# A change to a kernel

A Trainium2 kernel in Tile. Each change is traced through the code before it is run; then its result is given, and at the end why.

## The inputs

From the reference program:

~~~python
D_MODEL = 1024
BATCH = 1
SEQ = 256
DEPTH = 2
D_MIX = D_MODEL
D_FF = 2816
NSA_HEADS = 8
NSA_KV_GROUPS = 2
NSA_HEAD_DIM = 64
NSA_GROUP_SIZE = NSA_HEADS // NSA_KV_GROUPS
NSA_OUT = NSA_HEADS * NSA_HEAD_DIM
NSA_KV_DIM = NSA_KV_GROUPS * NSA_HEAD_DIM
CMP_BLOCK = 32
CMP_STRIDE = 16
SLC_BLOCK = 64
SLC_TOPK = 8
WINDOW = 512
Q_BLOCK = 128
POOL_WINDOWS = (2, 4, 8, 16)
POOL_GROUPS = 4
POOL_GROUP_DIM = 64
POOL_DIM = POOL_GROUPS * POOL_GROUP_DIM
GLA_HEADS = 4
GLA_KEY_DIM = 32
GLA_VAL_DIM = 64
GLA_GATE_RANK = 16
GLA_TAU = 16.0
GLA_CHUNK = 64
GLA_QK = GLA_HEADS * GLA_KEY_DIM
GLA_OUT = GLA_HEADS * GLA_VAL_DIM
IN_SPLITS = (NSA_OUT, NSA_KV_DIM, NSA_KV_DIM, NSA_KV_DIM, NSA_KV_DIM, NSA_KV_DIM, NSA_KV_DIM,
             3 * NSA_HEADS, POOL_DIM, GLA_QK, GLA_QK, GLA_OUT, GLA_GATE_RANK, GLA_OUT)
D_IN = NSA_OUT + 6 * NSA_KV_DIM + 3 * NSA_HEADS + POOL_DIM + 2 * GLA_QK + 2 * GLA_OUT + GLA_GATE_RANK
ALPHA = (2.0 * DEPTH) ** 0.25
LN_EPS = 1e-5
def setup_inputs(seed: int = 0) -> dict:
    key = jax.random.key(seed)
    ks = jax.random.split(key, 16)
    nrm = lambda k, shape, s: jax.random.normal(k, shape, jnp.float32) * s
    L = DEPTH
    return {
        "x": nrm(ks[0], (BATCH, SEQ, D_MODEL), 1.0),
        "ln_g": 1.0 + nrm(ks[1], (L, 3, D_MODEL), 0.05),
        "ln_b": nrm(ks[2], (L, 3, D_MODEL), 0.01),
        "ffn_wg": nrm(ks[3], (L, 2, D_MODEL, D_FF), D_MODEL ** -0.5),
        "ffn_wu": nrm(ks[4], (L, 2, D_MODEL, D_FF), D_MODEL ** -0.5),
        "ffn_wd": nrm(ks[5], (L, 2, D_FF, D_MODEL), BETA * D_FF ** -0.5),
        "w_in": nrm(ks[6], (L, D_MODEL, D_IN), D_MODEL ** -0.5),
        "w_out": nrm(ks[7], (L, D_MIX, D_MODEL), BETA * D_MIX ** -0.5),
        "cmp_pe": nrm(ks[8], (L, 2, CMP_BLOCK, NSA_HEAD_DIM), 0.1),
        "cmp_w1": nrm(ks[9], (L, 2, CMP_BLOCK * NSA_HEAD_DIM, NSA_HEAD_DIM), (CMP_BLOCK * NSA_HEAD_DIM) ** -0.5),
        "cmp_w2": nrm(ks[10], (L, 2, NSA_HEAD_DIM, NSA_HEAD_DIM), NSA_HEAD_DIM ** -0.5),
        "pool_w": nrm(ks[11], (L, POOL_GROUPS, POOL_GROUP_DIM, POOL_GROUP_DIM), POOL_GROUP_DIM ** -0.5),
        "pool_scale": 1.0 + nrm(ks[12], (L, POOL_DIM), 0.1),
        "gla_wa2": nrm(ks[13], (L, GLA_GATE_RANK, GLA_QK), GLA_GATE_RANK ** -0.5),
        "gla_ba": nrm(ks[14], (L, GLA_QK), 0.1),
        "gla_norm_g": 1.0 + nrm(ks[15], (L, GLA_OUT), 0.05),
    }
def setup_inputs(seed=0):
    import zlib
    import numpy as np
    out = dict(_drawn_inputs(seed))
    spreads = {}
    factors = {'cmp_pe': 5.413, 'gla_wa2': 3.987, 'gla_ba': 8.0, 'gla_norm_g': 7.548}
    for name, (base, spread) in spreads.items():
        noise = np.random.default_rng([zlib.crc32(name.encode()), seed]).standard_normal(out[name].shape)
        drawn = base * np.exp(spread * noise) if base else spread * noise
        out[name] = __import__('jax').numpy.asarray(drawn.astype(out[name].dtype))
    for name, factor in factors.items():
        out[name] = (out[name] * factor).astype(out[name].dtype)
    return out
~~~

## The kernel

This version passes the check below.

~~~python
from contextlib import ExitStack
import numpy as np
import concourse.bass as bass
import concourse.tile as tile
from concourse import mybir
import concourse._compat as _compat
def _warn_once_fixed(msg, *args, **kwargs):
    pass
_compat.warn_once_per_call_stack = _warn_once_fixed
_compat.log.warn_once_per_call_stack = _warn_once_fixed
bass.log.warn_once_per_call_stack = _warn_once_fixed
F32 = mybir.dt.float32
F32R = mybir.dt.float32r
BF16 = mybir.dt.bfloat16
U8 = mybir.dt.uint8
AF = mybir.ActivationFunctionType
ALU = mybir.AluOpType
AX = mybir.AxisListType
L = 2
D = 1024
DFF = 2816
NCH = DFF // 256
ALPHA = (2.0 * L) ** 0.25
LN_EPS = 1e-5
RMS_EPS = 1e-6
BIG = 1e30
GELU_C = 0.7978845608028654
POOL_WINDOWS = (2, 4, 8, 16)
W3 = 296
PLAN = ("S2 1 5 T0 6 a4 7 b4 d0 3 d1 2 a5 4 b5 S6 1 5 T2 6 d2 T4 7 d3 3 d4 2 d5 4 "
        "S8 1 5 T6 6 a10 7 d6 3 b10 2 d7 4 T10").split()
LAST = (10, 8, 9)
WARM = ((7, 512), (4, 128))
WIN_ORDER = (3, 0, 1, 2, 4)
ORDER = ("g0 k0 g1 q0 k1 c v0 a0 a0 a0 a0 q1 v1 a0 r1 a0 a1 a1 r0 a1 a1 a1 a1 a1 a1 a1 a1 s "
         "p0 l0 w0 w0 w0 p1 w0 w1 l1 w1 w0 w1 w1 w1")
TAGS = {
    "b2": (("c0", "c1", "qm"), 4),
    "b1": (("zr", "sq", "pl", "c2", "gr", "kv"), 3),
    "b05": (("c3", "az", "mn", "gaT", "qt", "kt", "kq"), 6),
    "P": (("P",), 4),
    "pT": (("pT",), 3),
}
def build(ctx, tc, d):
    nc = tc.nc
    PE, ACT, DVE, POOL = nc.tensor, nc.scalar, nc.vector, nc.gpsimd
    cst = ctx.enter_context(tc.tile_pool(name="cst", bufs=1))
    wp = ctx.enter_context(tc.tile_pool(name="wp", bufs=1))
    act = ctx.enter_context(tc.tile_pool(name="act", bufs=1))
    mix = ctx.enter_context(tc.tile_pool(name="mix", bufs=2))
    psum = ctx.enter_context(tc.tile_pool(name="psum", bufs=2, space=bass.MemoryType.PSUM))
    X = []
    ACT.preload_act_table_set("silu_and_others")
    ident = cst.tile([128, 128], F32, name="ident")
    nc.sync.dma_start(out=ident, in_=d["ident"])
    def load_x(t, h):
        if h == 0:
            X.append(act.tile([128, D], F32, name=f"x{t}"))
        s = slice(h * 512, (h + 1) * 512)
        nc.sync.dma_start(out=X[t][:, s], in_=d["x"][0, t * 128:(t + 1) * 128, s])
    def const(name, shape, dt=F32):
        c = cst.tile(shape, dt, name=name)
        nc.sync.dma_start(out=c, in_=d[name])
        return c
    cau = cst.tile([128, 256], F32, name="cau")
    POOL.memset(cau[:, 0:128], 0.0)
    glam = cst.tile([128, 128], U8, name="glam")
    K = {}
    def late_constants():
        for nm, shape in (("cmask", [128, 2, 16]), ("mask8", [128, 8]), ("hmask", [128, 4]),
                          ("band", [128, 4, 128]), ("bandp", [128, 2, 4, 16])):
            K[nm] = const(nm, shape)
        nc.sync.dma_start(out=cau[:, 128:256], in_=d["cau"])
        tl = mix.tile([128, 128], F32, name="glamf", tag="b2", bufs=4)
        nc.sync.dma_start(out=tl, in_=d["glam"])
        DVE.tensor_copy(out=glam, in_=tl)
    warmed = []
    last_pe = [None]
    def warm_up():
        for n, w in WARM[len(warmed):][:1]:
            warmed.append(bank("acc", 1) if not warmed else warmed[0])
            for i in range(n):
                last_pe[0] = PE.matmul(warmed[0][:, :w], zw[:, 0:128], zw[:, :w], start=True, stop=True)
    zw = mix.tile([128, 512], BF16, name="zw", tag="b2", bufs=4)
    DVE.memset(zw, 0.0)
    ones = cst.tile([128, 64], F32, name="ones")
    POOL.memset(ones, 1.0)
    mhalf = cst.tile([128, 4], F32, name="mhalf")
    POOL.memset(mhalf, -0.5)
    vbd = []
    ats = []
    for t in range(2):
        vbd.append(cst.tile([128, 2, 2, 64], F32, name=f"vbd{t}"))
        a = cst.tile([128, 4, 128], F32, name=f"at{t}")
        POOL.memset(a, 0.0)
        ats.append(a)
    grep = cst.tile([128, 4, 2, 16], F32, name="grep")
    POOL.memset(grep, 0.0)
    units = []
    def halves(src, w):
        units.append(lambda: [split_half(a, w) for a in src])
    def gate_up(l, f, c, q):
        return [d["wgu"][l, f, c, 2 * q + h] for h in range(2)]
    def seven(l, f, c):
        b11, b12, b21, b22 = [], [], [], []
        def load(to, src, pool, name, tags, bufs):
            for a, tag in zip(src, tags):
                to.append(pool.tile([128, 1024], F32, name=name, tag=tag, bufs=bufs))
                last_dma[0] = nc.sync.dma_start(out=to[-1], in_=a)
        def less(a, b, to):
            for x, y, z in zip(a, b, to):
                DVE.tensor_sub(out=z, in0=x, in1=y)
        def parts(ts):
            return [split_tile(x, 1024) for x in ts]
        def f1():
            load(b11, gate_up(l, f, c, 0), mix, "fa", ("qs0", "qs1"), 1)
            return parts(b11)
        def f5():
            load(b12, gate_up(l, f, c + 1, 0), wp, "fb", ("fb0", "fb1"), 1)
            less(b12, b11, b11)
            return parts(b11)
        def f6():
            load(b22, gate_up(l, f, c + 1, 1), mix, "fc", ("pT", "pT"), 3)
            less(b22, b11, b11)
            return parts(b11)
        def f7():
            less(b22, b12, b12)
            return parts(b12)
        def f2():
            load(b21, gate_up(l, f, c, 1), wp, "raw", ("raw", "raw"), 3)
            r = parts(b21)
            less(b21, b11, b11)
            return r
        return {"1": f1, "5": f5, "6": f6, "7": f7, "2": f2, "3": lambda: parts(b22), "4": lambda: parts(b11)}
    for l in range(L):
        def ffn_units(f):
            def down(c):
                if c >= 0:
                    halves([d["wd"][l, f, (2 * c + h) * 128:(2 * c + h + 1) * 128, :] for h in range(2)], 1024)
            for c in range(2):
                for q in range(2):
                    halves(gate_up(l, f, c, q), 1024)
            for x in PLAN:
                if x[0] == "S":
                    fs = seven(l, f, int(x[1:]))
                elif x[0] in "ab":
                    halves(gate_up(l, f, int(x[1:]), "ab".index(x[0])), 1024)
                elif x[0] == "d":
                    down(int(x[1:]))
                elif x[0] != "T":
                    units.append(fs[x])
            for c in LAST:
                down(c)
        ffn_units(0)
        for c in WIN_ORDER:
            for q in range(2):
                if c == 3:
                    halves([d["win3"][l, 2 * q + h] for h in range(2)], 2 * W3)
                else:
                    halves([d["win"][l, min(c, 3), 2 * q + h] for h in range(2)], 1024)
        for q in range(4):
            halves([d["wout"][l, (2 * q + h) * 128:(2 * q + h + 1) * 128, :] for h in range(2)], 1024)
        ffn_units(1)
    made = []
    last_dma = [None]
    x1_after = []
    def split_tiles():
        return (wp.tile([128, 1024], F32R, name="wh", bufs=8), wp.tile([128, 1024], F32R, name="wl", bufs=8))
    def split_tile(raw, w):
        wh, wl = split_tiles()
        ACT.activation(out=wh[:, :w], in_=raw[:, :w], func=AF.Copy)
        DVE.tensor_sub(out=wl[:, :w], in0=raw[:, :w], in1=wh[:, :w].bitcast(F32))
        return wh, wl
    def split_half(src, w, parts=1, between=None):
        raw = wp.tile([128, 1024], F32, name="raw", bufs=3)
        wh, wl = split_tiles()
        for i in range(parts):
            s = slice(i * w // parts, (i + 1) * w // parts)
            last_dma[0] = nc.sync.dma_start(out=raw[:, s], in_=src[:, s])
            if between:
                between[i]()
            ACT.activation(out=wh[:, s], in_=raw[:, s], func=AF.Copy)
            DVE.tensor_sub(out=wl[:, s], in0=raw[:, s], in1=wh[:, s].bitcast(F32))
        return wh, wl
    def split_weights(n):
        while len(made) < min(n, len(units)):
            made.append(units[len(made)]())
    pos = [0, 0]
    ahead = [1]
    def unit(t):
        u = pos[t]
        pos[t] += 1
        split_weights(u + 1 + ahead[0])
        return made[u]
    def both():
        u = unit(0)
        assert unit(1) is u
        return u
    pinned = [False]
    def pe(ins):
        if pinned[0]:
            tc.keep_in_program_order(ins)
        last_pe[0] = ins
    def mm3(ps, xh, xl, wh, wl, start, stop):
        pe(PE.matmul(ps, xh, wh, start=start, stop=False))
        pe(PE.matmul(ps, xh, wl, start=False, stop=False))
        pe(PE.matmul(ps, xl, wh, start=False, stop=stop))
    def split(hi, lo, src):
        ACT.activation(out=hi, in_=src, func=AF.Copy)
        DVE.tensor_sub(out=lo, in0=src, in1=hi.bitcast(F32))
    class Bank:
        def __init__(self):
            self.first = None
        def mm(self, out, lhsT, rhs):
            if self.first is None:
                self.first = PE.matmul(out, lhsT, rhs, start=True, stop=False, skip_group_check=True)
            else:
                with tc.issue_after(self.first.ins):
                    PE.matmul(out, lhsT, rhs, start=False, stop=True, skip_group_check=True)
    def bank(kind, t):
        return psum.tile([128, 512], F32, name=f"{kind}{t}", bufs=2 if kind == "acc" else 1)
    def transposes(t, srcs, kind="tr"):
        p = bank(kind, t)
        for i, s in enumerate(srcs):
            last_pe[0] = PE.transpose(p[:, i * 128:(i + 1) * 128], s, ident)
        return p
    XT = [None, None]
    def make_xT(t, qs=(0, 1), sums=None):
        if 0 in qs:
            XT[t] = (act.tile([128, 8, 128], F32R, name=f"xh{t}"), act.tile([128, 8, 128], F32R, name=f"xl{t}"))
        xh, xl = XT[t]
        for q in qs:
            p = transposes(t, [X[t][:, (4 * q + i) * 128:(4 * q + i + 1) * 128] for i in range(4)], ("tr", "acc")[q])
            split(xh[:, 4 * q:4 * q + 4, :], xl[:, 4 * q:4 * q + 4, :], p.rearrange("p (a b) -> p a b", a=4))
            if sums is not None:
                if (t, q) != (1, 1):
                    f = sums[t, q] = mix.tile([128, 512], F32, name=f"a{t}{q}", tag=("c40", "c41", "at011")[2 * t + q], bufs=1)
                    ACT.activation(out=f, in_=p, func=AF.Copy)
                else:
                    f = sums["s"] = mix.tile([128, 512], F32, name="s1", tag="vblk", bufs=1)
                    DVE.tensor_add(out=f, in0=p, in1=sums[1, 0])
    def make_sums(sums):
        s1, a11, a12, a21 = sums["s"], sums[0, 0], sums[0, 1], sums[1, 0]
        big = cst.tile([128, 2, 2, 4, 128], F32R, name="sb", tag="s_w1")
        def parts(f, i):
            tl = cst.tile([128, 2, 4, 128], F32R, name=f"sa{i}", tag=("ksh", "ksl")[i]) if i < 2 else big[:, i - 2]
            split(tl[:, 0], tl[:, 1], f.rearrange("p (a b) -> p a b", a=4))
            return tl[:, 0], tl[:, 1]
        yield parts(s1, 0)
        DVE.tensor_sub(out=s1, in0=s1, in1=a11)
        yield parts(s1, 1)
        DVE.tensor_sub(out=a21, in0=a11, in1=a21)
        yield parts(a21, 2)
        DVE.tensor_sub(out=a12, in0=a12, in1=s1)
        yield parts(a12, 3)
    lnp = {}
    def ln_params(l, i):
        if (l, i) not in lnp:
            r = []
            for nm in ("ln_g", "ln_b"):
                tl = act.tile([128, D], F32, name="lnp_" + nm)
                src = d[nm][l, i]
                src = bass.AP(tensor=src.tensor, offset=src.offset, ap=[[0, 128], [1, D]])
                (nc.gpsimd if l + i else nc.sync).dma_start(out=tl, in_=src)
                r.append(tl)
            lnp[l, i] = r
        return lnp[l, i]
    def layer_norm(t, accs, l, i):
        g, b = ln_params(l, i)
        x = X[t]
        st = mix.tile([128, 2, 6], F32, name=f"st{t}", bufs=1)
        for h in range(2):
            s = slice(h * 512, (h + 1) * 512)
            DVE.scalar_tensor_tensor(out=x[:, s], in0=x[:, s], scalar=ALPHA, in1=accs[h], op0=ALU.mult, op1=ALU.add)
            DVE.bn_stats(out=st[:, h, :], in_=x[:, s])
        mv = mix.tile([128, 2], F32, name=f"mv{t}", bufs=1)
        DVE.bn_aggr(out=mv, in_=st)
        ve = mix.tile([128, 2], F32, name=f"ve{t}", bufs=1)
        DVE.tensor_scalar(out=ve[:, 0:1], in0=mv[:, 1:2], scalar1=LN_EPS, scalar2=None, op0=ALU.add)
        POOL.tensor_tensor(out=ve[:, 1:2], in0=ve[:, 0:1], in1=mhalf[:, 0:1], op=ALU.pow)
        for h in range(2):
            s = slice(h * 512, (h + 1) * 512)
            DVE.scalar_tensor_tensor(out=x[:, s], in0=x[:, s], scalar=mv[:, 0:1], in1=g[:, s], op0=ALU.subtract,
                                     op1=ALU.mult)
            DVE.scalar_tensor_tensor(out=x[:, s], in0=x[:, s], scalar=ve[:, 1:2], in1=b[:, s], op0=ALU.mult,
                                     op1=ALU.add)
            if (l, i) == (L - 1, 2):
                nc.sync.dma_start(out=d["out"][0, t * 128:(t + 1) * 128, s], in_=x[:, s])
    class Ffn:
        def __init__(self, l, i, sums):
            self.l, self.i, self.sums = l, i, sums
            self.ps, self.hh, self.h = {}, {}, {}
            self.accs = [[], []]
            self.cc = 0
            self.free = [("g", 0), ("g", 1), ("tr", 0), ("tr", 1)]
        def bank(self):
            which = self.free.pop(0)
            return which, bank(*which)
        def glu(self, t, c, q):
            xh, xl = XT[t]
            if q == 0:
                self.ps[t] = self.bank() if c else (None, bank("acc", t))
            which, ps = self.ps[t]
            u = unit(t)
            for h in range(2):
                wh, wl = u[h]
                for kk in range(2):
                    k = 4 * q + 2 * h + kk
                    s = slice(kk * 512, kk * 512 + 512)
                    mm3(ps, xh[:, k, :], xl[:, k, :], wh[:, s], wl[:, s], k == 0, k == 7)
                    x1_after.append(last_pe[0])
            if q == 0:
                return
            if c % 2 == 0:
                hh = cst.tile([128, 2, 256], F32, name=f"hh{t}", tag=("zA", "zB")[t])
                self.hh[t, c // 2] = [hh[:, 0], hh[:, 1]]
            with tc.high_priority():
                sg = act.tile([128, 256], F32, name="sg", bufs=2)
                ACT.activation(out=sg, in_=ps[:, 0:256], func=AF.Silu)
                DVE.scalar_tensor_tensor(out=self.hh[t, c // 2][c % 2], in0=sg, scalar=0.5, in1=ps[:, 256:512],
                                         op0=ALU.mult, op1=ALU.mult)
            if which:
                self.free.append(which)
        def product(self, ps, x, first=True):
            xh, xl = x
            u = both()
            for h in range(2):
                wh, wl = u[h]
                for kk in range(2):
                    k = 2 * h + kk
                    s = slice(kk * 512, kk * 512 + 512)
                    for n, (a, w) in enumerate(((xh, wh), (xh, wl), (xl, wh))):
                        pe(PE.matmul(ps, a[:, k, :], w[:, s], start=first and k == 0 and n == 0, stop=k == 3 and n == 2,
                                     skip_group_check=True))
        def plan(self):
            a = [[tuple(p[:, 4 * q:4 * q + 4] for p in XT[t]) for q in range(2)] for t in range(2)]
            left = {"1": a[0][0], "2": a[0][1], "4": a[1][1]}
            sums = make_sums(self.sums)
            left["5"] = next(sums)
            def f32():
                self.cc += 1
                return mix.tile([128, 512], F32, name="cc", tag=("cc", "c40", "c41", "at011", "vblk")[self.cc % 5], bufs=1)
            def copy(b):
                r = f32()
                ACT.activation(out=r, in_=b, func=AF.Copy)
                return r
            for x in PLAN:
                if x[0] == "S":
                    c = int(x[1:])
                    (w1, b1), (w5, b5) = self.bank(), self.bank()
                    if not m0 and c == 8:
                        with tc.issue_after(last_dma[0].ins):
                            late_constants()
                            m0.append(Mix(0))
                            ln_params(0, 0)
                elif x[0] in "abTd":
                    for t in range(2):
                        if x[0] == "T":
                            self.h_T(t, int(x[1:]) // 2)
                        elif x[0] == "d":
                            self.down(t, int(x[1:]))
                        else:
                            self.glu(t, int(x[1:]), "ab".index(x[0]))
                    continue
                else:
                    if x in "673" and x not in left:
                        left[x] = next(sums)
                    self.product(b1 if x in "1674" else b5, left[x], x in "152")
                with tc.high_priority():
                    if x == "1":
                        c11 = copy(b1)
                    elif x == "6":
                        u = copy(b1)
                    elif x == "7":
                        c22 = copy(b1)
                        DVE.tensor_add(out=c22, in0=b5, in1=c22)
                        self.gated(1, c + 1, c22)
                    elif x == "3":
                        DVE.tensor_add(out=u, in0=b5, in1=u)
                        self.gated(0, c + 1, u)
                    elif x == "2":
                        DVE.tensor_add(out=c11, in0=b5, in1=c11)
                        self.gated(0, c, c11)
                        self.free.append(w5)
                    elif x == "4":
                        self.gated(1, c, b1, f32())
                        self.free.append(w1)
        def gated(self, t, c, x, to=None):
            if to is None:
                to = x
            ACT.activation(out=to[:, 0:256], in_=x[:, 0:256], func=AF.Silu)
            DVE.scalar_tensor_tensor(out=to[:, 0:256], in0=to[:, 0:256], scalar=0.5, in1=x[:, 256:512], op0=ALU.mult,
                                     op1=ALU.mult)
            self.hh.setdefault((t, c // 2), [None, None])[c % 2] = to
        def h_T(self, t, g):
            src = self.hh.pop((t, g))
            if 2 * g == NCH - 1:
                src = src[:1]
            n = 2 * len(src)
            which, p = self.bank()
            for i, x in enumerate(x[:, j * 128:(j + 1) * 128] for x in src for j in range(2)):
                pe(PE.transpose(p[:, i * 128:(i + 1) * 128], x, ident))
            with tc.high_priority():
                hi = mix.tile([128, 4, 128], F32R, name="hi", tag="P", bufs=4)
                lo = mix.tile([128, 4, 128], F32R, name="lo", tag="b2", bufs=4)
                split(hi[:, 0:n], lo[:, 0:n], p[:, 0:128 * n].rearrange("p (a b) -> p a b", a=n))
            self.h[t, g] = (hi, lo)
            self.free.append(which)
        def down(self, t, c):
            accs = self.accs[t]
            if c == 0:
                accs.extend([bank("acc", t), bank("acc", t)])
            u = unit(t)
            hi, lo = self.h[t, c // 2]
            order = [(kk, h) for kk in range(2) for h in range(2)]
            if c == LAST[-1]:
                order.sort(key=lambda o: o[1])
            for kk, h in order:
                wh, wl = u[kk]
                s = slice(h * 512, h * 512 + 512)
                k = 2 * (c % 2) + kk
                mm3(accs[h], hi[:, k, :], lo[:, k, :], wh[:, s], wl[:, s],
                    c == 0 and kk == 0, c == LAST[-1] and kk == 1)
        def middle(self):
            ahead[0] = 3
            pinned[0] = True
            self.plan()
            ahead[0] = 1
            pinned[0] = False
        def end(self, t, sums):
            self.h_T(t, 4)
            for c in LAST:
                self.down(t, c)
            layer_norm(t, self.accs[t], self.l, self.i)
            if (self.l, self.i) != (L - 1, 2):
                make_xT(t, sums=sums)
    def layer_small(l):
        s = {}
        q = nc.gpsimd if l else nc.sync
        def ld(nm, shape, src):
            tl = cst.tile(shape, F32, name="s_" + nm)
            q.dma_start(out=tl, in_=src)
            s[nm] = tl
        ld("wa2", [128, 128], d["wa2"][l])
        ld("cols", [128, 3], d["cols"][l])
        ng = d["gla_norm_g"][l]
        ld("ng", [128, 256], bass.AP(tensor=ng.tensor, offset=ng.offset, ap=[[0, 128], [1, 256]]))
        ld("pe", [128, 2, 8, 4], d["pe"][l])
        ld("w1", [128, 16, 128], d["w1"][l])
        ld("w2k", [128, 128], d["w2k"][l])
        ld("w2v", [128, 64], d["w2v"][l])
        ld("pw", [128, 2, 128], d["pw"][l])
        return s
    class Mix:
        def __init__(self, l):
            self.l = l
            self.sm = layer_small(l)
            self.t = [dict(), dict()]
            self.sums = {}
            self.zA = cst.tile([128, 8, 16, 4], F32, name="zA")
            self.zB = cst.tile([128, 8, 16, 4], F32, name="zB")
            self.ksh = cst.tile([128, 2, 2, 256], F32R, name="ksh")
            self.ksl = cst.tile([128, 2, 2, 256], F32R, name="ksl")
    def mt(t, name, shape, dt=F32):
        for tag, (names, n) in TAGS.items():
            if name in names:
                return mix.tile(shape, dt, name=f"{name}{t}", tag=tag, bufs=n)
        return mix.tile(shape, dt, name=f"{name}{t}", bufs=1)
    def win_mm(m, t, n, kind):
        xh, xl = XT[t]
        ps = bank(kind, t)
        for q in range(2):
            u = unit(t)
            for h in range(2):
                wh, wl = u[h]
                for kk in range(2):
                    k = 4 * q + 2 * h + kk
                    s = slice(kk * n, kk * n + n)
                    mm3(ps[:, :n], xh[:, k, :], xl[:, k, :], wh[:, s], wl[:, s], k == 0, k == 7)
        return ps
    def chunk_gates(m, t):
        v, sm = m.t[t], m.sm
        ps = win_mm(m, t, W3, "g")
        grs = v["grs"] = mt(t, "grs", [128, 256])
        c3 = mt(t, "c3", [128, 128])
        ACT.activation(out=c3, in_=ps[:, 168:296], func=AF.Copy)
        if t == 0:
            silu = ACT.activation(out=grs, in_=ps[:, 0:256], func=AF.Silu)
            with tc.issue_after(silu.ins):
                m.table = ACT.preload_act_table_set("natural_log_exp_and_others")
        else:
            gr = mt(t, "gr", [128, 256])
            ACT.activation(out=gr, in_=ps[:, 0:256], func=AF.Copy)
        eg = v["eg"] = mt(t, "eg", [128, 3, 4, 2])
        egf = eg.rearrange("p a b c -> p (a b c)")
        with tc.issue_after(m.table.ins):
            ACT.activation(out=egf, in_=c3[:, 104:128], func=AF.Exp, scale=-1.0)
        DVE.tensor_scalar(out=egf, in0=egf, scalar1=1.0, scalar2=None, op0=ALU.add)
        if t == 1:
            ACT.activation(out=grs, in_=gr, func=AF.Exp, scale=-1.0)
            DVE.tensor_scalar(out=grs, in0=grs, scalar1=1.0, scalar2=None, op0=ALU.add)
            DVE.reciprocal(out=grs, in_=grs)
            POOL.tensor_mul(out=grs, in0=grs, in1=gr)
        POOL.tensor_mul(out=grs, in0=grs, in1=sm["ng"])
        p = transposes(t, [c3])
        gaT = mt(t, "gaT", [128, 128])
        DVE.tensor_copy(out=gaT, in_=p[:, 0:128])
        zp = bank("tr", t)
        PE.matmul(zp[:, 0:128], sm["wa2"], gaT, start=True, stop=True)
        az = mt(t, "az", [128, 128])
        mn = mt(t, "mn", [128, 128])
        ba = sm["cols"][:, 0:1]
        ACT.activation(out=az, in_=zp[:, 0:128], func=AF.Abs, bias=ba)
        DVE.tensor_scalar(out=mn, in0=zp[:, 0:128], scalar1=ba, scalar2=0.0, op0=ALU.add, op1=ALU.min)
        ACT.activation(out=az, in_=az, func=AF.Exp, scale=-1.0)
        ACT.activation(out=az, in_=az, func=AF.Ln, bias=1.0)
        DVE.tensor_sub(out=mn, in0=mn, in1=az)
        bc = mt(t, "bc", [128, 128])
        for c in range(2):
            s = slice(c * 64, c * 64 + 64)
            DVE.tensor_tensor_scan(out=bc[:, s], data0=ones, data1=mn[:, s], initial=0.0, op0=ALU.mult, op1=ALU.add)
        bl = mt(t, "bl", [128, 2])
        DVE.tensor_scalar(out=bl, in0=bc[:, 63:128:64], scalar1=1.0 / 16, scalar2=None, op0=ALU.mult)
        eb = v["eb"] = mt(t, "eb", [128, 128])
        enb = v["enb"] = mt(t, "enb", [128, 128])
        ekh = v["ekh"] = mt(t, "ekh", [128, 128])
        ACT.activation(out=eb, in_=bc, func=AF.Exp, scale=1.0 / 16)
        ACT.activation(out=enb, in_=bc, func=AF.Exp, scale=-1.0 / 16)
        for c in range(2):
            s = slice(c * 64, c * 64 + 64)
            ACT.activation(out=ekh[:, s], in_=bc[:, s], func=AF.Exp, scale=-1.0 / 16, bias=bl[:, c:c + 1])
    def chunk_keys(m, t):
        sm = m.sm
        ps = win_mm(m, t, 512, "acc")
        c0 = mt(t, "c0", [128, 4, 2, 64])
        ACT.activation(out=c0, in_=ps[:, 0:256].rearrange("p (a d) -> p a d", a=4)[:, :, None, :].to_broadcast([128, 4, 2, 64]),
                       func=AF.Copy)
        kv = mt(t, "kv", [128, 256])
        ACT.activation(out=kv, in_=ps[:, 256:512], func=AF.Copy)
        p = transposes(t, [c0[:, i].rearrange("p a d -> p (a d)") for i in range(4)])
        pk = p.rearrange("p (b g c) -> p g b c", b=2, g=2)
        ts = slice(t * 128, (t + 1) * 128)
        split(m.ksh[:, :, :, ts], m.ksl[:, :, :, ts], pk)
        p2 = transposes(t, [kv[:, 0:128], kv[:, 128:256]])[:, 0:256].rearrange("p (a b) -> p a b", a=2)
        zr = mt(t, "zr", [128, 8, 8, 4])
        zr5 = zr.rearrange("p a i (k g) -> p a i k g", k=2)
        for g in range(2):
            for par in range(2):
                src = p2[g * 64:(g + 1) * 64].rearrange("p k (i a r) -> p k i a r", a=8, r=2)[:, :, :, :, par]
                dst = zr5[par * 64:(par + 1) * 64, :, :, :, g].rearrange("p a i k -> p k i a")
                DVE.tensor_copy(out=dst, in_=src)
        for ab, z in ((0, m.zA), (1, m.zB)):
            DVE.tensor_tensor(out=z[:, :, t * 8:t * 8 + 8, :], in0=zr,
                              in1=sm["pe"][:, ab, :, None, :].to_broadcast([128, 8, 8, 4]), op=ALU.add)
    def compress(m):
        sm = m.sm
        hp = bank("tr", 1)
        for ab, z in ((0, m.zA), (1, m.zB)):
            for pp in range(8):
                PE.matmul(hp[:, 0:60], sm["w1"][:, ab * 8 + pp, :], z[:, pp, ab:ab + 15, :].rearrange("p a b -> p (a b)"),
                          start=(ab == 0 and pp == 0), stop=(ab == 1 and pp == 7))
        xg = mt("", "xg", [128, 2, 15])
        for kv in range(2):
            DVE.tensor_copy(out=xg[kv * 64:(kv + 1) * 64],
                            in_=hp[kv * 64:(kv + 1) * 64, 0:60].rearrange("p (i k g) -> p k g i", k=2, g=2)[:, kv])
        gs = mt("", "tg", [128, 2, 15])
        DVE.tensor_mul(out=gs, in0=xg, in1=xg)
        DVE.scalar_tensor_tensor(out=gs, in0=gs, scalar=0.044715, in1=xg, op0=ALU.mult, op1=ALU.mult)
        DVE.scalar_tensor_tensor(out=gs, in0=gs, scalar=-30.0, in1=xg, op0=ALU.max, op1=ALU.add)
        ACT.activation(out=gs, in_=gs, func=AF.Exp, scale=-2.0 * GELU_C)
        DVE.tensor_scalar(out=gs, in0=gs, scalar1=1.0, scalar2=None, op0=ALU.add)
        DVE.reciprocal(out=gs, in_=gs)
        DVE.tensor_mul(out=gs, in0=gs, in1=xg)
        DVE.tensor_copy(out=grep[:, :, :, 0:15], in_=gs[:, None, :, :].to_broadcast([128, 4, 2, 15]))
        kp = bank("tr", 1)
        gflat = grep.rearrange("p a b c -> p (a b c)")
        PE.matmul(kp[:, 0:128], sm["w2k"], gflat, start=True, stop=True)
        kcb = m.kcb = mt("", "kcb", [128, 2, 2, 16], F32R)
        split(kcb[:, :, 0], kcb[:, :, 1], kp[:, 0:32].rearrange("p (a b) -> p a b", a=2))
        vp = bank("tr", 1)
        PE.matmul(vp[:, 0:64], gflat, sm["w2v"], start=True, stop=True)
        vblk = m.vblk = mt("", "vblk", [128, 8, 64])
        DVE.tensor_tensor(out=vblk, in0=vp[:, None, 0:64].to_broadcast([128, 8, 64]),
                          in1=K["mask8"][:, :, None].to_broadcast([128, 8, 64]), op=ALU.mult)
    def chunk_values(m, t):
        v, l = m.t[t], m.l
        eb, enb, ekh = v["eb"], v["enb"], v["ekh"]
        ps = win_mm(m, t, 512, "acc")
        ACT.activation(out=vbd[t], in_=ps[:, 0:256].rearrange("p (b g c) -> p b g c", b=2, g=2), func=AF.Copy)
        c2 = mt(t, "c2", [128, 256])
        DVE.tensor_copy(out=c2, in_=ps[:, 256:512])
        p = transposes(t, [c2[:, 0:128], c2[:, 128:256]])
        gqT, gkT = p[:, 0:128], p[:, 128:256]
        qt = mt(t, "qt", [128, 128])
        kt = mt(t, "kt", [128, 128])
        DVE.tensor_mul(out=qt, in0=gqT, in1=eb)
        DVE.tensor_mul(out=kt, in0=gkT, in1=enb)
        kq = mt(t, "kq", [128, 128])
        DVE.tensor_mul(out=kq[:, 0:64], in0=gkT[:, 0:64], in1=ekh[:, 0:64])
        DVE.tensor_copy(out=kq[:, 64:128], in_=kt[:, 64:128])
        qm = mt(t, "qm", [128, 2, 4, 64])
        DVE.tensor_tensor(out=qm, in0=qt.rearrange("p (c q) -> p c q", c=2)[:, :, None, :].to_broadcast([128, 2, 4, 64]),
                          in1=K["hmask"][:, None, :, None].to_broadcast([128, 2, 4, 64]), op=ALU.mult)
        qm2 = qm.rearrange("p c h q -> p c (h q)")
        a1 = bank("tr", t)
        bk = Bank()
        bk.mm(a1[:, 0:256], kt, qm2[:, 0, :])
        bk.mm(a1[:, 256:512], kq, qm2[:, 1, :])
        at = ats[t]
        for c in range(2):
            s = slice(c * 64, c * 64 + 64)
            DVE.copy_predicated(out=at[:, :, s], mask=glam[:, None, s].to_broadcast([128, 4, 64]),
                                data=a1[:, c * 256:(c + 1) * 256].rearrange("p (a b) -> p a b", a=4))
        if t == 0:
            kh0 = m.kh0 = mt(t, "kh0", [128, 128])
            DVE.tensor_scalar(out=kh0[:, 0:64], in0=kq[:, 0:64], scalar1=eb[:, 127:128], scalar2=None, op0=ALU.mult)
            DVE.tensor_mul(out=kh0[:, 64:128], in0=gkT[:, 64:128], in1=ekh[:, 64:128])
        else:
            kh0 = m.kh0
            kh1 = mt(t, "kh1", [128, 128])
            DVE.tensor_scalar(out=kh1, in0=kh0, scalar1=eb[:, 63:64], scalar2=None, op0=ALU.mult)
            a3 = bank("tr", t)
            PE.matmul(a3[:, 0:256], kh0, qm2[:, 0, :], start=True, stop=True)
            PE.matmul(a3[:, 256:512], kh1, qm2[:, 1, :], start=True, stop=True)
            at01 = v["at01"] = mt(t, "at01", [128, 4, 128])
            for c in range(2):
                ACT.activation(out=at01[:, :, c * 64:(c + 1) * 64],
                               in_=a3[:, c * 256:(c + 1) * 256].rearrange("p (a b) -> p a b", a=4), func=AF.Copy)
    def chunk_queries(m, t):
        v = m.t[t]
        ps = win_mm(m, t, 512, "g")
        qs = v["qs"] = mt(t, "qs", [128, 8, 128], F32R)
        ps8 = ps.rearrange("p (a d) -> p a d", a=8)
        for q in range(2):
            c1 = mt(t, "c1", [128, 4, 2, 64])
            ACT.activation(out=c1, in_=ps8[:, 4 * q:4 * q + 4, None, :].to_broadcast([128, 4, 2, 64]), func=AF.Copy)
            p = transposes(t, [c1[:, i].rearrange("p a d -> p (a d)") for i in range(4)])
            p4 = p.rearrange("p (a b) -> p a b", a=4)
            o = qs[:, 4 * q:4 * q + 4, :]
            ACT.activation(out=o, in_=p4, func=AF.Copy, scale=-0.125)
            DVE.scalar_tensor_tensor(out=o[64:128], in0=p4[64:128], scalar=-0.125, in1=o[64:128].bitcast(F32), op0=ALU.mult,
                                     op1=ALU.subtract)
    def chunk_rest(m, t):
        v = m.t[t]
        ps = win_mm(m, t, 512, "g")
        c4 = v["c4"] = mt(t, "c4", [128, 512])
        ACT.activation(out=c4, in_=ps, func=AF.Copy)
    def cat_tiles(m, t):
        v = m.t[t]
        if "cat" not in v:
            v["cat"] = (act.tile([128, 8, 128], F32R, name=f"ch{t}", tag=f"xh{t}"),
                        act.tile([128, 8, 128], F32R, name=f"cl{t}", tag=f"xl{t}"))
        return v["cat"]
    def attention(m, t):
        v = m.t[t]
        qs, eg = v["qs"], v["eg"]
        cf = mt(t, "cf", [128, 4, 2, 2])
        sums = mt(t, "sums", [128, 4, 2, 2])
        mx = mt(t, "mx", [128, 4, 2, 2])
        if t == 0:
            items = [(j, (0, 1)) for j in range(4)]
            nk = 128
        else:
            items = [(j, (g,)) for j in range(4) for g in range(2)]
            nk = 256
        ng = 512 // nk
        P = {}
        def softmax(i):
            j, gs = items[i]
            gsl = slice(gs[0], gs[-1] + 1)
            sc = bank(("acc", "g")[i % 2], t)
            sc3 = sc.rearrange("p (a b) -> p a b", a=ng)
            bk = Bank()
            for n, g in enumerate(gs):
                for kk in (m.ksh, m.ksl):
                    bk.mm(sc3[:, 2 * n:2 * n + 2, :], qs[:, 2 * j + g, :], kk[:, g, :, 0:nk])
            pj = P[i] = mt(t, "P", [128, ng, nk])
            cfv = cf[:, j, gsl, :].rearrange("p a b -> p (a b)")
            for k in range(ng):
                g, br = gs[k // 2], k % 2
                DVE.tensor_tensor_reduce(out=pj[:, k, :], in0=sc3[:, k, :], in1=cau[:, 256 - nk:256], scale=1.0,
                                         scalar=BIG, op0=ALU.add, op1=ALU.min, accum_out=mx[:, j, g, br:br + 1])
                m.last_exp = ACT.activation(out=pj[:, k, :], in_=pj[:, k, :], func=AF.Exp, scale=-1.0,
                                            bias=mx[:, j, g, br:br + 1], accum_out=sums[:, j, g, br:br + 1])
            DVE.tensor_mul(out=cf[:, j, gsl], in0=sums[:, j, gsl], in1=eg[:, 1:3, j, gsl].rearrange("p b g -> p g b"))
            DVE.reciprocal(out=cfv, in_=cfv)
            DVE.tensor_tensor(out=pj, in0=pj, in1=cfv[:, :, None].to_broadcast([128, ng, nk]), op=ALU.mult)
        C = {}
        def cmp_softmax():
            kcb = m.kcb
            sc = bank("tr", t)
            bk = Bank()
            for h in range(8):
                bk.mm(sc[:, h * 32:(h + 1) * 32], qs[:, h, :], kcb[:, h % 2].rearrange("p a b -> p (a b)"))
            sc4 = sc[:, 0:256].rearrange("p (a k b) -> p a k b", a=8, k=2)
            pc = C["pc"] = mt(t, "pc", [128, 8, 16])
            m8 = mt(t, "m8", [128, 8])
            DVE.tensor_tensor(out=pc, in0=sc4[:, :, 0, :], in1=K["cmask"][:, t, None, :].to_broadcast([128, 8, 16]),
                              op=ALU.add)
            DVE.tensor_tensor(out=pc, in0=pc, in1=sc4[:, :, 1, :], op=ALU.add)
            DVE.tensor_reduce(out=m8, in_=pc, axis=AX.X, op=ALU.min)
            DVE.tensor_scalar(out=m8, in0=m8, scalar1=BIG / 10, scalar2=None, op0=ALU.min)
            DVE.tensor_tensor(out=pc, in0=pc, in1=m8[:, :, None].to_broadcast([128, 8, 16]), op=ALU.subtract)
            ACT.activation(out=pc, in_=pc, func=AF.Exp, scale=-1.0)
            DVE.tensor_reduce(out=m8, in_=pc, axis=AX.X, op=ALU.add)
            DVE.tensor_scalar(out=m8, in0=m8, scalar1=0.5, scalar2=None, op0=ALU.max)
            DVE.tensor_mul(out=m8, in0=m8, in1=eg[:, 0].rearrange("p a b -> p (a b)"))
            DVE.reciprocal(out=m8, in_=m8)
            DVE.tensor_tensor(out=pc, in0=pc, in1=m8[:, :, None].to_broadcast([128, 8, 16]), op=ALU.mult)
        def cmp_transpose():
            p = transposes(t, [C["pc"].rearrange("p a b -> p (a b)")])
            pcT = C["pcT"] = mt(t, "pcT", [128, 128])
            DVE.tensor_copy(out=pcT, in_=p[:, 0:128])
        bks = [Bank(), Bank()]
        op = []
        PT = {}
        def transpose_p(i):
            pj = P.pop(i).rearrange("p a b -> p (a b)")
            p = transposes(t, [pj[:, k * 128:(k + 1) * 128] for k in range(4)])
            j, gs = items[i]
            if j % 2 == 0:
                PT[j // 2, gs[0]] = mt(t, "pT", [128, 4, 2, 128])
            ACT.activation(out=PT[j // 2, gs[0]][:, :, j % 2, :], in_=p.rearrange("p (a b) -> p a b", a=4), func=AF.Copy)
        def values(i):
            j, gs = items[i]
            if j % 2 == 0 or gs[-1] == 0:
                return
            if not op:
                op.append(bank("acc", t))
            jj = j // 2
            pts = (PT[jj, 0], PT.pop((jj, 0))) if t == 0 else (PT.pop((jj, 0)), PT.pop((jj, 1)))
            for br in range(2):
                for k in range(t + 1):
                    for g in range(2):
                        n = (g * 2 + br) if t == 0 else (br * 2 + k)
                        bks[g].mm(op[0][g * 64:(g + 1) * 64, jj * 256:(jj + 1) * 256], vbd[k][:, br, g, :],
                                  pts[g][:, n].rearrange("p a b -> p (a b)"))
        n = len(items)
        softmax(0)
        softmax(1)
        cmp_softmax()
        yield
        transpose_p(0)
        for i in range(n):
            if i + 2 < n:
                softmax(i + 2)
            if i + 1 < n:
                transpose_p(i + 1)
            if i == 1:
                cmp_transpose()
            values(i)
            yield
        for j in range(4):
            with tc.issue_after(bks[0].first.ins):
                bks[1].mm(op[0][:, j * 128:(j + 1) * 128], m.vblk[:, 2 * j:2 * j + 2, :].rearrange("p a b -> p (a b)"),
                          C["pcT"])
        cth, ctl = cat_tiles(m, t)
        split(cth[:, 0:4, :], ctl[:, 0:4, :], op[0].rearrange("p (a b) -> p a b", a=4))
        yield
    def gla_out(m, t):
        v = m.t[t]
        at, c4 = ats[t], v["c4"]
        cth, ctl = cat_tiles(m, t)
        ob = bank("tr", t)
        if t == 0:
            for h in range(4):
                PE.matmul(ob[:, h * 64:(h + 1) * 64], at[:, h, :], c4[:, h * 64:(h + 1) * 64], start=True, stop=True)
        else:
            c40 = m.t[0]["c4"]
            bk = Bank()
            for h in range(4):
                s = slice(h * 64, (h + 1) * 64)
                bk.mm(ob[:, s], v["at01"][:, h, :], c40[:, s])
                bk.mm(ob[:, s], at[:, h, :], c4[:, s])
        ob4 = ob[:, 0:256].rearrange("p (a b) -> p a b", a=4)
        sq = mt(t, "sq", [128, 4, 64])
        ACT.activation(out=sq, in_=ob4, func=AF.Square)
        ms = mt(t, "ms", [128, 8])
        DVE.tensor_reduce(out=ms[:, 0:4], in_=sq, axis=AX.X, op=ALU.add)
        DVE.tensor_scalar(out=ms[:, 0:4], in0=ms[:, 0:4], scalar1=1.0 / 64, scalar2=RMS_EPS, op0=ALU.mult, op1=ALU.add)
        POOL.tensor_tensor(out=ms[:, 4:8], in0=ms[:, 0:4], in1=mhalf, op=ALU.pow)
        DVE.tensor_tensor(out=sq, in0=ob4, in1=ms[:, 4:8, None].to_broadcast([128, 4, 64]), op=ALU.mult)
        sqf = sq.rearrange("p a b -> p (a b)")
        DVE.tensor_mul(out=sqf, in0=sqf, in1=v["grs"])
        p = transposes(t, [sqf[:, 0:128], sqf[:, 128:256]])
        split(cth[:, 6:8, :], ctl[:, 6:8, :], p[:, 0:256].rearrange("p (a b) -> p a b", a=2))
    def pooling(m, t):
        v, sm = m.t[t], m.sm
        c4 = v["c4"]
        cth, ctl = cat_tiles(m, t)
        pb = bank("tr", t)
        bks = [Bank(), Bank()]
        for pr in range(2):
            for s in range(2):
                g = 2 * pr + s
                us = slice(256 + g * 64, 256 + (g + 1) * 64)
                o = pb[s * 64:(s + 1) * 64, pr * 128:(pr + 1) * 128]
                bks[s].mm(o, c4[:, us], K["band"][:, g, :])
            for s in range(2):
                g = 2 * pr + s
                us = slice(256 + g * 64, 256 + (g + 1) * 64)
                o = pb[s * 64:(s + 1) * 64, pr * 128:pr * 128 + 16]
                bks[s].mm(o, m.t[0]["c4"][:, us], K["bandp"][:, t, g, :])
        pl = mt(t, "pl", [128, 2, 128])
        DVE.tensor_copy(out=pl, in_=pb[:, 0:256].rearrange("p (a b) -> p a b", a=2))
        yp = bank("tr", t)
        for pr in range(2):
            PE.matmul(yp[:, pr * 128:(pr + 1) * 128], sm["pw"][:, pr, :], pl[:, pr, :], start=True, stop=True)
        for pr in range(2):
            sc_ = sm["cols"][:, 1 + pr:2 + pr]
            s = yp[:, pr * 128:(pr + 1) * 128]
            ACT.activation(out=cth[:, 4 + pr, :], in_=s, func=AF.Copy, scale=sc_)
            DVE.scalar_tensor_tensor(out=ctl[:, 4 + pr, :], in0=s, scalar=sc_, in1=cth[:, 4 + pr, :].bitcast(F32),
                                     op0=ALU.mult, op1=ALU.subtract)
    def wout(m, t):
        cth, ctl = cat_tiles(m, t)
        accs = [bank("acc", t), bank("acc", t)]
        for q in range(4):
            u = unit(t)
            order = [(kk, h) for kk in range(2) for h in range(2)]
            if q == 3:
                order.sort(key=lambda o: o[1])
            for kk, h in order:
                k = 2 * q + kk
                wh, wl = u[kk]
                s = slice(h * 512, h * 512 + 512)
                mm3(accs[h], cth[:, k, :], ctl[:, k, :], wh[:, s], wl[:, s], k == 0, k == 7)
            yield
        layer_norm(t, accs, m.l, 1)
        make_xT(t, sums=m.sums)
    def run(g, n=None):
        k = 0
        while n is None or k < n:
            if next(g, "end") == "end":
                return
            k += 1
    def ffn(l, i, sums, after):
        f = Ffn(l, i, sums)
        if (l, i) == (0, 0):
            warm_up()
            load_x(0, 0)
            make_xT(0, (0,), sums)
            with tc.issue_after(last_pe[0].ins):
                warm_up()
            first = split_half(gate_up(0, 0, 0, 0)[0], 1024, 2, (lambda: load_x(0, 1), lambda: load_x(1, 0)))
            with tc.issue_after(last_pe[0].ins):
                make_xT(0, (1,), sums)
            load_x(1, 1)
            made.append([first, split_half(gate_up(0, 0, 0, 0)[1], 1024)])
            f.glu(0, 0, 0)
            with tc.issue_after(x1_after[0].ins):
                make_xT(1, sums=sums)
            f.glu(1, 0, 0)
            f.glu(0, 0, 1)
            f.glu(1, 0, 1)
            f.glu(0, 1, 0)
        else:
            f.glu(0, 0, 0)
            f.glu(0, 0, 1)
            f.glu(0, 1, 0)
            f.glu(1, 0, 0)
            f.glu(1, 0, 1)
        f.glu(0, 1, 1)
        f.glu(1, 1, 0)
        f.glu(1, 1, 1)
        f.middle()
        for t in range(2):
            f.end(t, after)
    m0 = []
    sums = {}
    for l in range(L):
        ffn(l, 0, sums, None)
        m = m0[0] if l == 0 else Mix(l)
        att = [attention(m, t) for t in range(2)]
        out = [wout(m, t) for t in range(2)]
        for op in ORDER.split():
            t = int(op[1]) if len(op) > 1 else 0
            if op == "c":
                compress(m)
            elif op == "s":
                with tc.issue_after(m.last_exp.ins):
                    ACT.preload_act_table_set("silu_and_others")
            elif op[0] == "a":
                run(att[t], 1)
            elif op[0] == "w":
                run(out[t], 1)
            else:
                {"g": chunk_gates, "k": chunk_keys, "q": chunk_queries, "v": chunk_values, "r": chunk_rest, "p": pooling,
                 "l": gla_out}[op[0]](m, t)
        for g in att + out:
            assert next(g, "end") == "end"
        nxt = {}
        ffn(l, 2, m.sums, nxt)
        sums = nxt
def _layout(inp):
    f = {k: np.asarray(v) for k, v in inp.items()}
    a = {}
    c = np.ascontiguousarray
    for k in ("x", "ln_g", "ln_b", "gla_norm_g"):
        a[k] = c(f[k])
    a["wd"] = c(f["ffn_wd"])
    wg = f["ffn_wg"].reshape(L, 2, 4, 2, 128, NCH, 256)
    wu = f["ffn_wu"].reshape(L, 2, 4, 2, 128, NCH, 256)
    gu = np.stack([wg, wu], axis=6)
    a["wgu"] = c(gu.transpose(0, 1, 5, 2, 4, 3, 6, 7).reshape(L, 2, NCH, 4, 128, 1024))
    q = [h * 64 + np.arange(64) for j in range(4) for h in (j, 4 + j)]
    r = np.arange
    gl = np.array([1280 + (g * 4 + j) * 3 + br for br in range(3) for j in range(4) for g in range(2)])
    chunks = [
        np.concatenate([r(768, 896), r(1024, 1152), r(512, 640), r(640, 768)]),
        np.concatenate(q),
        np.concatenate([r(896, 1024), r(1152, 1280), r(1560, 1688), r(1688, 1816)]),
        np.concatenate([r(1816, 2072), r(1304, 1560)]),
    ]
    wi = f["w_in"].reshape(L, 4, 2, 128, 2344)
    a["win"] = c(np.stack([wi[..., ch] for ch in chunks], axis=1).transpose(0, 1, 2, 4, 3, 5).reshape(L, 4, 4, 128, 1024))
    c3 = np.concatenate([r(2088, 2344), r(2072, 2088), gl])
    a["win3"] = c(wi[..., c3].transpose(0, 1, 3, 2, 4).reshape(L, 4, 128, 2 * W3))
    rows = np.concatenate(q + [r(512, 768), r(768, 1024)])
    a["wout"] = c(f["w_out"][:, rows, :])
    pe = f["cmp_pe"].reshape(L, 2, 2, 8, 2, 64)
    pe = pe.transpose(0, 4, 5, 2, 3, 1).reshape(L, 128, 2, 8, 2)
    a["pe"] = c(np.repeat(pe, 2, axis=4))
    w1 = f["cmp_w1"].reshape(L, 2, 16, 128, 64)
    a["w1"] = c(w1.transpose(0, 3, 2, 1, 4).reshape(L, 128, 16, 128))
    w2 = f["cmp_w2"]
    dt = w2.dtype
    a["w2k"] = np.zeros((L, 128, 128), dt)
    a["w2k"][:, :64, :64] = w2[:, 0]
    a["w2k"][:, :64, 64:] = w2[:, 0]
    a["w2v"] = np.zeros((L, 128, 64), dt)
    a["w2v"][:, 64:] = w2[:, 1]
    a["pw"] = np.zeros((L, 128, 2, 128), dt)
    for g in range(4):
        s = (g % 2) * 64
        a["pw"][:, s:s + 64, g // 2, s:s + 64] = f["pool_w"][:, g]
    a["wa2"] = np.zeros((L, 128, 128), dt)
    a["wa2"][:, 88:104] = f["gla_wa2"]
    a["cols"] = c(np.concatenate([f["gla_ba"][:, :, None], f["pool_scale"].reshape(L, 2, 128).transpose(0, 2, 1)], axis=2))
    f4 = np.float32
    i, j = np.arange(128)[:, None], np.arange(128)[None, :]
    a["ident"] = np.eye(128, dtype=f4)
    a["cau"] = np.where(j <= i, 0, BIG).astype(f4)
    n = np.arange(16)[None, None, :]
    tt = np.arange(2)[None, :, None] * 128 + i[:, :, None]
    a["cmask"] = np.where((n < 15) & (n * 16 + 31 <= tt), 0, BIG).astype(f4)
    a["mask8"] = (np.arange(8)[None, :] == i // 16).astype(f4)
    a["hmask"] = np.where(np.arange(4)[None, :] == i // 32, 32.0 ** -0.5, 0).astype(f4)
    a["glam"] = (i <= j).astype(f4)
    band = np.zeros((128, 4, 128), f4)
    bandp = np.zeros((128, 2, 4, 16), f4)
    for g, w in enumerate(POOL_WINDOWS):
        win = (i <= j) & (i > j - w)
        band[:, g] = np.where(win, f4(1) / f4(w), 0) - (i == j)
        bandp[:, 0, g] = np.where(win & (j < w), f4(1) / (j + 1).astype(f4) - f4(1) / f4(w), 0)[:, :16]
        bandp[:, 1, g] = np.where(i - 128 > j - w, f4(1) / f4(w), 0)[:, :16]
    a["band"], a["bandp"] = band, bandp
    return {k: c(v) for k, v in a.items()}
def kernel(**inputs):
    import concourse.bacc as bacc
    from concourse.bass_utils import run_bass_kernel_spmd
    nc = bacc.Bacc("TRN2", target_bir_lowering=False, num_devices=1, dynamic_dma_scratch_size=8192)
    arrays, d = {}, {}
    for name, a in _layout(inputs).items():
        arrays["in_" + name] = a
        d[name] = nc.dram_tensor("in_" + name, a.shape, mybir.dt.from_np(a.dtype), kind="ExternalInput").ap()
    d["out"] = nc.dram_tensor("out_0_dram", (1, 256, D), F32, kind="ExternalOutput").ap()
    with tile.TileContext(nc) as tc:
        with ExitStack() as ctx:
            build(ctx, tc, d)
    r = run_bass_kernel_spmd(nc, [arrays], core_ids=[0])
    return r.results[0]["out_0_dram"]
~~~

## The check

Each version is built for the chip and then run in the instruction-level simulator with its race detector on. The run must end, and the outputs must be finite and agree with the reference within bounds. A version can fail by a data race, a semaphore race, a deadlock, NaN or inf, wrong values, a read of memory that it has not written, or a refusal by the build. The simulator fills memory that was never written with NaN and refuses most reads of bytes that still belong to an earlier tile. Tile gives a tile its slot at its first write; tiles of one tag take their slots in the order in which the code first writes them, while other ready work may be reordered; a deadlock over slots is found when the kernel is built. The race detector takes semaphore waits and drains, with what follows from them, as order. Queue order serves between TensorE's matmuls and transposes, except in the row-tile case below; on another engine it does not order a compute instruction's write after an earlier compute instruction's read, whatever the distance. It also counts as data races, when nothing orders them, two engines on one PSUM bank and 32-partition quadrant, reads included; two matmuls from different row tiles of one tiling mode into one bank and quadrant; and two Pool instructions in which different Q7 cores both read or both write the same 16 partitions, the cores being counted from each operand's start partition. A wait on an engine's compute instruction covers its earlier compute instructions. Most reads of SBUF or PSUM bytes last written under another tensor's name are refused, padding included.

## Change 1, to the kernel above

~~~diff
--- before.py
+++ after.py
@@ -27,8 +27,8 @@
 GELU_C = 0.7978845608028654
 POOL_WINDOWS = (2, 4, 8, 16)
 W3 = 296
-PLAN = ("S2 1 5 T0 6 a4 7 b4 d0 3 d1 2 a5 4 b5 S6 1 5 T2 6 d2 T4 7 d3 3 d4 2 d5 4 "
-        "S8 1 5 T6 6 a10 7 d6 3 b10 2 d7 4 T10").split()
+PLAN = ("a2 T0 b2 S4 1 5 a3 6 b3 7 T2 d0 3 d1 2 4 S6 1 5 T4 6 d2 7 d3 3 a10 2 b10 4 "
+        "S8 1 5 T6 6 d4 7 T10 d5 3 d6 2 d7 4").split()
 LAST = (10, 8, 9)
 WARM = ((7, 512), (4, 128))
 WIN_ORDER = (3, 0, 1, 2, 4)
@@ -336,7 +336,6 @@
             a = [[tuple(p[:, 4 * q:4 * q + 4] for p in XT[t]) for q in range(2)] for t in range(2)]
             left = {"1": a[0][0], "2": a[0][1], "4": a[1][1]}
             sums = make_sums(self.sums)
-            left["5"] = next(sums)
             def f32():
                 self.cc += 1
                 return mix.tile([128, 512], F32, name="cc", tag=("cc", "c40", "c41", "at011", "vblk")[self.cc % 5], bufs=1)
@@ -363,7 +362,7 @@
                             self.glu(t, int(x[1:]), "ab".index(x[0]))
                     continue
                 else:
-                    if x in "673" and x not in left:
+                    if x in "5673" and x not in left:
                         left[x] = next(sums)
                     self.product(b1 if x in "1674" else b5, left[x], x in "152")
                 with tc.high_priority():
~~~

### Trace

1. Hunks.
- PLAN: the sevens become S4, S6, S8; chunks 2, 3 and 10 go through `glu`; T and d tokens move. This touches the unit order, `self.free` banks, tags zA/zB, cc/c40/c41/at011/vblk, P and b2 (4 slots each), wh/wl (8).
- `left["5"] = next(sums)` is removed from the head of `plan`.
- `"673"` becomes `"5673"`: the first `next(sums)` runs at the first token 5. This touches ksh, ksl, s_w1.

2. Coverage. Chunks 0,1 precede the plan; then a2/b2, a3/b3, S4 (4,5), S6 (6,7), S8 (8,9), a10/b10. T0, T2, T4, T6 and T10 are in the plan, `h_T(t, 4)` in `end`. d0..d7 are in the plan, LAST gives 10, 8, 9. `ffn_units` and `plan` walk the same PLAN, so units match their consumers.

3. Generator order. First uses come as 5, 6, 7, 3, matching the four yields as before. The sums tiles hold c40, c41, at011, vblk. `f32` counts cc=1 (c11, tag c40 = a11), 2 (u, c41 = a12), 3 (at011), 4 (vblk). c11 waits for `less`-style reads of a11 in yields 2 and 3. Token 6 has `first` false and must follow the c11 copy of b1; yield 3 needs `parts(s1, 1)` and DVE subtractions only, no PE work. u waits for yield 4, also PE-free. The old plan has the same dependences one chunk pair earlier; no cycle forms.

4. Python-level pops. `hh[t,1]`: created at b2 (`c % 2 == 0`), filled at b3, popped at T2 after b3. T4 follows S4's token 4, T6 follows S6's token 4, T10 follows b10. d2, d3 follow T2; d4, d5 follow T4; d6, d7 follow T6. All keys exist.

5. Banks, `free = [g0, g1, tr0, tr1]` in rotation. a2 takes two, T0 borrows from the other two, b2 returns two. S4 takes two, a3 takes the other two, b3 returns them, T2 finds two. In S6, a10 takes the other two; token 2 frees w5, b10 frees both, token 4 frees w1. T4, T6, T10 each run with two free. The list never empties.

6. zA/zB, one slot each. hh group 1 is written at b2 after T0 has read group 0. Group 5 is written at b10, after T2. With `not m0 and c == 8`, Mix creates `self.zA` at S8; its first write is in `chunk_keys`, after T10. Order holds.

7. f32 slots across sevens. S4: c11=c40 (gated t0,c4), u=c41 (t0,c5), c22=at011 (t1,c5), f=vblk (t1,c4), all read by T4's transposes. S6: cc=5 gives "cc" for c11; cc=6 gives c41's predecessor c40 for u. u comes at token 6, after T4 in `S6 1 5 T4 6`. c22=c41, f=at011. S8: c11 = cc=9, vblk, free since T4; u = cc=10, "cc", at token 6 after T6. c22=c40, f=c41, both released by T6. Closed by T preceding 6.

8. Tags P and b2, four slots. Each T takes two, released by its last down. Old plan: T0, d0 d1, T2, d2, T4 (T0 released), d3, T6 (after d3), d6, T10 after d5. At most two groups were live. New plan: T0 (2 live), T2 (4), d0 d1 release T0 (2), T4 (4), d2 d3 release T2 (2), T6 (4), d4, then T10 asks for a fifth and sixth `hi`/`lo`. The live ones are T4's, still read by d5, and T6's, read by d6 and d7. All of those come after T10 in `T10 d5 3 d6`.

9. Is that a cycle? `middle` sets `pinned[0] = True`, so PE work stays in program order. T10, t=0: transposes write a bank p, and `split` waits for a P slot. T10, t=1 takes the other free bank, since `free` holds two besides S8's b1 and b5; its transposes need no slot. d5, t=0 then needs `self.h[0,2]`, its unit and `accs`, none from T10. So PE can proceed to d5 if the scheduler leaves the waiting split unissued and issues others: slots are given at first write and other ready work may be reordered. d5's unit was traced three tokens ahead (`ahead[0] = 3`), before T10; its wh/wl slots free as token 5 finishes. The adds and `gated` after token 7 precede T10. d5 t=0 releases T4's t=0 pair, d5 t=1 the other, and both T10 splits run. The suspicion of step 8 closes: a stall, not a cycle. The banks T10 holds are next needed in `end`.

10. Other b2 users. `glamf` at S8 in the first ffn is written after T4's `lo`: T0 and T2 are released by d3, so T4's two plus glamf make three; its DVE copy frees it, and T6 takes two. zw is long released.

11. Unit tags. `seven` loads fc into pT (3 slots, two per seven); b22 is last read by token 3, before the next token 6. raw, fb and qs follow the unchanged token order 1 5 6 7 3 2 4. No new tile or shape is added, so space is unchanged. The delayed `parts(s1, 0)` still reads s1 before `tensor_sub(out=s1...)` overwrites it, in generator order.

12. Weighing. No operand, bank pairing or arithmetic changes; Tile emits the waits. The riskiest spot is T10's `hi`/`lo` request with four slots live, closed because `down(t, 5)` reads only `self.h[t, c // 2]` = group 2 and needs nothing queued behind the split. A slot deadlock there is the residual risk. The forecast is a pass.

Verdict before the run: it passes the check (chance of passing: 66 in 100).

### Result

The version deadlocked.

~~~text
DeadlockException: Deadlock detected!
Tile lnp_ln_g_5962 (needed by I-5963, InstDMACopy from kernel.py::264) is waiting for a slot of tag 'lnp_ln_g' (without tag= or offset=, a tile's tag is its name) of pool 'act' (bufs=1); all of that tag's slots are held by lnp_ln_g_4414.
Tile lnp_ln_b_5964 (needed by I-5965, InstDMACopy from kernel.py::264) is waiting for a slot of tag 'lnp_ln_b' (without tag= or offset=, a tile's tag is its name) of pool 'act' (bufs=1); all of that tag's slots are held by lnp_ln_b_4416.
Tile fb_5135 (needed by I-5136, InstDMACopy from kernel.py::109) is waiting for a slot of tag 'fb0' of pool 'wp' (bufs=1); all of that tag's slots are held by fb_4718.
Tile fb_5137 (needed by I-5138, InstDMACopy from kernel.py::109) is waiting for a slot of tag 'fb1' of pool 'wp' (bufs=1); all of that tag's slots are held by fb_4720.
Tile fc_5166 (needed by I-5167, InstDMACopy from kernel.py::109) is waiting for a slot of tag 'pT' of pool 'mix' (bufs=3); all of that tag's slots are held by fc_4821, fc_4823, fc_5164.
Tile fa_5099 (needed by I-5100, InstDMACopy from kernel.py::109) is waiting for a slot of tag 'qs0' of pool 'mix' (bufs=1); all of that tag's slots are held by fa_4706.
Tile fa_5101 (needed by I-5102, InstDMACopy from kernel.py::109) is waiting for a slot of tag 'qs1' of pool 'mix' (bufs=1); all of that tag's slots are held by fa_4708.
Tile wh_4557 (needed by I-4560, InstActivation from kernel.py::182) is waiting for a slot of tag 'wh' (without tag= or offset=, a tile's tag is its name) of pool 'wp' (bufs=8); all of that tag's slots are held by wh_4295, wh_4301, wh_4331, wh_4337, wh_4391, wh_4397, wh_4533, wh_4539.
Tile tr0_4452 (needed by I-4453, InstMatmult from kernel.py::401) is waiting for a slot of tag 'tr0' (without tag= or offset=, a tile's tag is its name) of pool 'psum' (bufs=1); all of that tag's slots are held by tr0_4434.
[cut]
~~~

## Trying a fix

The message has `tr0_4452`, wanted by the transpose in `h_T` (line 401), waiting for `tr0_4434`. Counting allocations from `lnp_ln_g_4414` puts 4434 in `make_xT(0, sums=...)` and 4452 in `h_T(1, 4)`, at the end of a third-norm FFN. `make_xT(0)` copies that bank into `a00`, tag c40. S8's cc=10 is `u`, so `c22` takes c40 and `f` takes c41; both hold chunks 9 and 8 of t=1 until `h_T(1, 4)` reads them. Hence the copy waits for that `h_T`, which waits for the copied bank. The new PLAN leaves `free` as g0, tr0, g1, tr1, against g1, g0, tr0, tr1 before. The repair can keep `end` off the banks of `make_xT`. Sorting `free` there picks g0 and leaves the plan whole.

~~~diff
--- before.py
+++ after.py
@@ -428,4 +428,5 @@
             pinned[0] = False
         def end(self, t, sums):
+            self.free.sort()
             self.h_T(t, 4)
             for c in LAST:
~~~

Sorted tuples put g0 first, so both final `h_T` calls use g0, which `make_xT` never touches. The t=1 transposes then release c40 and c41, and the copies of `a00` and `a01` follow. The second use of g0 waits only for the first split, whose P and b2 slots come free with d7; T10 and group 4 make four live pairs of halves. No space is added. A later slot cycle in layer 1, or a race hidden by the failed build, remains possible. Chance of passing: 85 in 100.

The patched version passed the check.

The build completes and the patched version, with PLAN, the `"5673"` test and T10 before d5 intact, passes, which confirms the bank cycle; it was not run on a chip. The printed part of the message shows only the wait for `tr0`; the wait for c40 is read from the code, since the rest of the message is cut. The patch cures the fault. It gives up one overlap: both group 4 `h_T` calls now take g0, so the t=1 transposes wait for the t=0 split to read it. They could alternate g0 and g1 instead.

## Why change 1 failed

The deciding rule is Tile's: a tag with one slot passes to the next tile only after the last reader of the present one, and tiles of one tag are first written in code order. A PSUM bank copied into such a slot therefore stays held until that reader has run.

Of the FFNs, only `ffn(0, 2)` reaches the copy in `end`: `after` is None for `ffn(l, 0)`, and `ffn(1, 2)` skips `make_xT`. The kernel before the change was protected by the rotation alone, which gave g0 to `h_T(1, 4)`.

On a chip. The build stops while the instructions are being ordered, so no program exists and nothing reaches a chip.

The trace in hindsight. Steps 2 and 9 name `end`, but no step traced it. Step 5 closed the banks with "The list never empties": it counted entries without following their names and stopped at the end of PLAN. The sentence is also false: the list is empty after `a3` and after `a10`, though no pop finds it so. The list it starts from is not the one at the head of the plan either, since chunk 1's `glu` calls have rotated it to [tr0, tr1, g0, g1]. Writing the list out token by token gives tr0 for `h_T(1, 4)`, the tag that `make_xT(0)` takes directly.

Step 7 placed S8's "c22=c40, f=c41" correctly but asked only when those slots became free. It did not ask who reads the tiles or who wants `c40` next. The printed `tag=("c40", "c41", "at011")[2 * t + q]` in `make_xT` answers that.

Step 12's "No operand, bank pairing or arithmetic changes" is false for the banks, and for chunks 2 to 5, which trade places between `glu` and the seven products. Its "riskiest spot", T10, was not where the deadlock lay.

The T10 suspicion of steps 8 and 9 was closed correctly: the patched version keeps `T10 d5` in that order and builds.

To carry over. When a schedule string reorders pops and appends of a rotating list of one-slot PSUM banks, carry the list by name past the schedule into the code that follows. Check each later pop against direct requests for the same tag and against the tiles whose readers must first wait for a slot of a full tag.
